# A change to a kernel

A Trainium2 kernel in raw Bass. Each change is traced through the code before it is run; then its result is given, and at the end why.

## The inputs

From the reference program:

~~~python
D_MODEL = 1024
BATCH = 1
SEQ = 256
DEPTH = 2
DEC_BATCH = 1
DEC_SEQ = 64
PAST_LEN = 256
CHUNK = 64
D_PLE = 256
N_ATT = (DEPTH + 1) // 2
N_REC = DEPTH // 2
HEAD_DIM = 64
FOX_HEADS = 8
Q_BLOCK = 128
SWA_HEADS = 8
SWA_KV_HEADS = 2
SWA_GROUP = SWA_HEADS // SWA_KV_HEADS
WINDOW = 128
WINDOW_CHUNKS = WINDOW // CHUNK
ML_HEADS = 4
ML_QK = 128
ML_V = 256
D_FF = 4096
CONV_W = 3
EPS = 1e-6
NEG = -1e30
ATT_SIZES = (FOX_HEADS * HEAD_DIM, FOX_HEADS * HEAD_DIM, FOX_HEADS * HEAD_DIM, FOX_HEADS, SWA_HEADS * HEAD_DIM, SWA_KV_HEADS * HEAD_DIM, SWA_KV_HEADS * HEAD_DIM)
REC_SIZES = (ML_HEADS * ML_QK, ML_HEADS * ML_QK, ML_HEADS * ML_V, ML_HEADS, ML_HEADS, ML_HEADS * ML_V)
ATT_IN = 3 * FOX_HEADS * HEAD_DIM + FOX_HEADS + SWA_HEADS * HEAD_DIM + 2 * SWA_KV_HEADS * HEAD_DIM
REC_IN = 2 * ML_HEADS * ML_QK + 2 * ML_HEADS * ML_V + 2 * ML_HEADS
ATT_OUT = (FOX_HEADS + SWA_HEADS) * HEAD_DIM
REC_OUT = ML_HEADS * ML_V
~~~

The reference program's inputs, by name, type and shape:

~~~text
x_prompt: float32 [1, 256, 1024]
x_sample: float32 [1, 64, 1024]
p_prompt: float32 [2, 1, 256, 256]
p_sample: float32 [2, 1, 64, 256]
cache_fox_k: float32 [1, 1, 256, 8, 64]
cache_fox_v: float32 [1, 1, 256, 8, 64]
cache_fox_logf: float32 [1, 1, 256, 8]
cache_swa_k: float32 [1, 1, 128, 2, 64]
cache_swa_v: float32 [1, 1, 128, 2, 64]
state_mlstm_c: float32 [1, 1, 4, 128, 256]
state_mlstm_n: float32 [1, 1, 4, 128]
state_mlstm_m: float32 [1, 1, 4]
state_ffn_conv: float32 [2, 1, 2, 4096]
ln_mix_pre: float32 [2, 1024]
ln_mix_post: float32 [2, 1024]
ln_ffn_pre: float32 [2, 1024]
ln_ffn_post: float32 [2, 1024]
w_att_in: float32 [1, 1024, 2312]
fox_fb: float32 [1, 8]
swa_sink: float32 [1, 8]
w_att_out: float32 [1, 1024, 1024]
w_rec_in: float32 [1, 1024, 3080]
rec_ig_b: float32 [1, 4]
rec_fg_b: float32 [1, 4]
rec_norm: float32 [1, 1024]
w_rec_out: float32 [1, 1024, 1024]
w_ffn_up: float32 [2, 1024, 8192]
ffn_conv_w: float32 [2, 3, 4096]
ffn_conv_b: float32 [2, 4096]
w_ffn_down: float32 [2, 4096, 1024]
w_ple: float32 [2, 256, 1024]
w_ple_gate: float32 [2, 1024, 1024]
~~~

## The kernel

This version passes the check below. Parts that the changes do not touch are left out, as marked.

~~~python
from contextlib import ExitStack
import concourse.bass as bass
from concourse import mybir
ACT = mybir.ActivationFunctionType
ALU = mybir.AluOpType
F32 = mybir.dt.float32
F32R = mybir.dt.float32r
X = mybir.AxisListType.X
P = 128
D = 1024
KT = D // P
TP, TS = 256, 64
T = TP + TS
FF = 4096
FT = FF // P
PAST = 256
HD = 64
NH = 8
MH, DK, DV = 4, 128, 256
EPS = 1e-6
NEG = -1e30
R = 4
TOK = [(0, 128), (128, 128), (256, 64)]
TURNED = [(slice(0, P), slice(0, P)), (slice(P, TP), slice(0, P)), (slice(T - P, T), slice(TS, P))]
ATT_COLS = [2056, 2184] + [1544 + P * p for p in range(4)] + [512 * j + P * p for p in range(4) for j in range(3)]
REC_UNITS = ([("q", h) for h in range(4)] + [("k", h) for h in range(4)] + [("v", j) for j in range(4)] + [("og", 0), ("og", 1), ("v", 4), ("v", 5)]
             + [("og", 2), ("og", 3), ("v", 6), ("v", 7)] + [("og", j) for j in range(4, 8)])
REC_COLS = [{"q": 0, "k": 512, "v": 1024, "og": 2056}[kind] + P * j for kind, j in REC_UNITS]
REC_AT = {unit: i for i, unit in enumerate(REC_UNITS)}
UNITS, at = {}, 0
for l, n_in in ((0, len(ATT_COLS)), (1, len(REC_COLS))):
    for name, n in ((f"in{l}", n_in), (f"out{l}", 8), (f"ple_a{l}", 1), (f"up{l}", 2 * FT), (f"down{l}", FT), (f"ple_b{l}", 1), (f"gate{l}", 8)):
        UNITS[name] = at
        at += n
N_UNITS = at
AHEAD = 3
FIRST = 2
WARM = 16
K_ORDER = [4, 5, 6, 7, 0, 1, 2, 3]
def attention_events():
    e = [("u", 4), ("cache", 4), ("pe", 0), ("pe", 1), ("par", 0), ("u", 5),
         ("S", 0), ("pe", 2), ("pe", 3), ("vt", 0), ("norm", 0), ("u", 6), ("PT", 0), ("cache", 0),
         ("S", 1), ("cache", 1), ("par", 2), ("par", 3), ("u", 7), ("norm", 1), ("PV", 0), ("narrow", 0), ("cache", 2), ("cache", 3), ("o", 0), ("u", 8),
         ("PT", 1), ("S", 2), ("u", 9), ("norm", 2), ("PV", 1), ("vt", 1), ("lf", 0), ("o", 1), ("u", 10)]
    for s in range(2, 6):
        e += [("PT", s), ("S", s + 1)]
        e += [("u", 2 * s + 7), ("norm", s + 1)] if s < 5 else [("norm", s + 1), ("u", 2 * s + 7)]
        e += [("PV", s)] + ([("vt", s - 1)] if s > 2 else [])
        e += [("o", s)] + ([("u", 2 * s + 8)] if s < 5 else [])
    e += [("PT", 6), ("S", 7)]
    e += [("out", k) for k in range(4)] + [("norm", 7), ("PV", 6), ("o", 6), ("out", 4), ("out", 5), ("PT", 7), ("out", 6), ("PV", 7), ("o", 7)]
    return e
def attention_steps_of_vector():
    e = [step for step in attention_events() if step[0] != "norm"]
    behind = {0: ("pe", 3), 1: ("par", 3)}
    for s in range(8):
        e.insert(e.index(behind.get(s, ("S", s))) + 1, ("norm", s))
    return e
def recurrent_events():
    def units(*at):
        return [("unit", i) for i in at]
    e = units(0, 1) + [("stats",)] + units(2) + [("narrow",)] + units(3, 4, 5, 6) + [("rows",)] + units(7)
    e += [("spread", h) for h in range(MH)] + units(8) + [("W", 0), ("ktok", 0)] + units(9) + [("W", 1), ("ktok", 1)] + units(10) + [("vtok", 0)] + units(11)
    e += [("Y", 0)] + units(12) + [("scale", 0), ("vtok", 1), ("W", 2), ("ktok", 2)] + units(13) + [("Y", 1), ("Cs", 0)] + units(14)
    e += [("scale", 1), ("heads", 0)] + units(15) + [("W", 3), ("ktok", 3)] + units(16) + [("vtok", 2), ("Cs", 1)] + units(17) + [("Y", 2)] + units(18)
    e += [("scale", 2), ("heads", 1)] + units(19) + [("Cs", 2)] + units(20) + [("vtok", 3)] + units(21) + [("Y", 3)] + units(22) + [("scale", 3), ("heads", 2)]
    e += units(23) + [("Cs", 3)]
    return e + [("out", 0), ("out", 1), ("heads", 3)] + [("out", k) for k in range(2, 6)]
def group_order():
    o = [("par", 1)] + [("x", j) for j in range(KT)] + [("in0", i) for i in range(4)]
    for name, i in attention_events():
        if name == "u":
            o.append(("in0", i))
        elif name == "PT":
            o += [("pt_e", i), ("pt_o", i), ("pt_s", i)]
        elif name == "PV":
            o.append(("o", i))
        elif name == "narrow":
            o.append(("narrow0", 0))
        elif name in ("par", "cache", "vt", "pe", "lf"):
            o.append((name, i))
        elif (name, i) == ("out", 0):
            o += [("out0", 0), ("out0", 1)]
    for l in range(2):
        if l:
            for e in recurrent_events():
                if e[0] == "unit":
                    o.append(("in1", e[1]))
                elif e[0] == "narrow":
                    o.append(("narrow1", 0))
                elif e[0] in ("rows", "spread", "W", "ktok", "Cs"):
                    o.append((e[0], e[1] if len(e) > 1 else 0))
                elif e[0] in ("vtok", "heads"):
                    o += [(e[0], 2 * e[1]), (e[0], 2 * e[1] + 1)]
                elif e[0] == "Y":
                    o += [("Y", 3 * e[1] + t) for t in range(3)]
                elif e == ("out", 0):
                    o += [("out1", 0), ("out1", 1)]
        o += [(f"out{l}", i) for i in range(2, 8)]
        ple = [(f"ple{l}", i) for i in range(8)]
        o += [("Cp", h) for h in range(MH)] + ple[0:4] if l else [("kt", 0), ("kt", 1)] + ple[0:2] + [("kt", i) for i in range(2, 5)] + ple[2:4]
        o += [(f"up{l}", i) for i in range(2 * FT)]
        o += [(f"down{l}", 0), (f"cs{l}", 0)] + [(f"down{l}", i) for i in range(1, 8)] + ple[4:8]
        o += [(f"gate{l}", i) for i in range(8 if l == 0 else 7)]
    return o + [("y", 0), ("y", 1), ("y", 2), ("gate1", 7), ("y", 3), ("y", 4), ("y", 5), ("y_end", 0), ("y_end", 1)]
GROUPS = {key: n for n, key in enumerate(group_order())}
assert len(GROUPS) == len(group_order())
def group_banks():
    fixed = {("pt_e", 7): 4, ("pt_o", 7): 5, ("pt_s", 7): 6}
    fixed.update({("o", s): 7 for s in range(8)})
    fixed.update({("y_end", 0): 4, ("y_end", 1): 5})
    fixed.update({("x", j): b for j, b in enumerate((4, 5, 6, 7, 2, 3, 4, 6))})
    fixed.update({("par", 1): 3, ("in0", 4): 6, ("in0", 5): 7})
    fixed.update({(f"ple{l}", i): 4 + i for l in range(2) for i in (2, 3)})
    upper = ("rows", "spread", "W", "Y", "Cs")
    banks, turn, last, previous = [], [0, 0], {}, []
    for n, key in enumerate(group_order()):
        b = fixed.get(key)
        if b is None:
            k = int(key[0] in upper)
            b = 4 * k + turn[k] % 4
            turn[k] += 1
        banks.append(b)
        previous.append(last.get(b))
        last[b] = n
    return banks, previous
BANKS, PREVIOUS = group_banks()
NORMS = {f"{stage}{l}": 4 * l + i for l in range(2) for i, stage in enumerate(("mixpre", "mixpost", "ffnpre", "ffnpost"))}
DIRECT = 3
WHOLE = ("mixpre0", "mixpre1")
ADDED = {stage: range(DIRECT + 1 if stage.startswith("ffnpre") else 1, KT if stage in WHOLE else KT - 1) for stage in NORMS}
def added(stage, n):
    return sum(len(ADDED[s]) for s in NORMS if NORMS[s] < NORMS[stage]) + n
def eights(stage, j):
    return 8 * (NORMS[stage] // 2) + j + 1
def encoder_step(nc, I, O):
    ctx = ExitStack()
    with ctx:
        def sb(name, shape, dt=F32):
            return ctx.enter_context(nc.sbuf_tensor(name, shape, dt))
        made = {}
        def sem(name):
            if name not in made:
                made[name] = ctx.enter_context(nc.semaphore(name))
            return made[name]
        ARENA = 2 * FT * T * 4
# ... lines 147 to 149 left out
        FH = nc_at("hidden_hi", [P, FT, T], F32R, offset=base)
        FL = nc_at("hidden_lo", [P, FT, T], F32R, offset=base + FT * T * 4)
        scr0 = base + 8 * T * 4
        scr1 = base + FT * T * 4 + 24 * T * 4
        OH, OL = FH[:, 0:8, :], FL[:, 24:32, :]
        cursor = [scr0]
        def scratch(name, shape, dt=F32):
            n = 4
            for s in shape[1:]:
                n *= s
            a = cursor[0]
            cursor[0] += (n + 31) // 32 * 32
            assert cursor[0] <= scr1, (name, cursor[0] - scr1)
            return nc_at(name, shape, dt, offset=a)
# ... lines 164 to 196 left out
        QB = scratch("QB", [P, 8, P])
        MFox = scratch("MFox", [P, 384])
        MSwa = scratch("MSwa", [P, 256])
        MS = scratch("MS", [P, T])
# ... lines 201 to 214 left out
        MT = scratch("MT", [P, 448])
        C = scratch("C", [P, MH, DV + 1])
        Y = scratch("Y", [P, 2, 3, DV])
        wide = scratch("wide", [P, KT, 100], F32R)
        NM = scratch("NM", [P, T], F32R)
        selM = scratch("selM", [P, MH], F32R)
        G = scratch("G", [P, T])
# ... lines 222 to 226 left out
        xT = sb("xT", [P, KT, T])
# ... lines 228 to 244 left out
        PC = sb("PC", [P, 2, P])
        NC = sb("NC", [P, 2, P])
# ... lines 247 to 254 left out
        ident = sb("ident", [P, P])
        ones = sb("ones", [P, P])
# ... lines 257 to 262 left out
        bank = [ctx.enter_context(nc.psum_tensor(f"bank{i}", [P, 512], F32)) for i in range(8)]
# ... lines 264 to 266 left out
        def gid(name, i=0):
            return GROUPS[name, i]
        def gbank(g):
            return bank[BANKS[g]]
        def done(g):
            return bank_done[BANKS[g]]
        READ = {}
        def read_by(name, signal, n, earlier=0):
            for i in range(n):
                READ[gid(name, i)] = (signal, earlier + i + 1)
# ... lines 277 to 315 left out
        def bank_free(eng, g):
            if PREVIOUS[g] is not None:
                name, value = READ[PREVIOUS[g]]
                eng.wait_ge(sem(name), value)
        def bank_full(eng, g, it=0):
            signal, value = FULL[g]
            eng.wait_ge(signal, value + it)
        def y_columns(half):
            return slice(0, 512) if half == 0 else slice(512, 896)
        def x_added(eng, stage, j):
            eng.wait_ge(sem("x_vector"), KT * (NORMS[stage] // 2) + j + 1)
        def add_squares(eng, ops, stage):
            base = ADDED[stage][0] - 1
            for n, j in enumerate(ADDED[stage]):
                eng.wait_ge(sem("sq"), 8 * NORMS[stage] + j + 1)
                if n:
                    eng.wait_ge(sem("sq_added"), added(stage, n))
                ops.tensor_tensor(sqb[:, base, :], sqb[:, base, :], sqb[:, j, :], ALU.add).then_inc(sem("sq_added"), 1)
        def pieces(s):
            n = T if s > 3 else P + TS
            return [(4, 0, 0, P), (4, P, P, TP), (5, 0, 384, P), (5, P, 384 + P, TP), (6, 0, 768, n)]
        block = ctx.enter_context(nc.Block())
        @block.sync
        def _(sp):
# ... lines 340 to 342 left out
            def col_unit(w, c):
                return w[:, c:c + P].rearrange("(k p) c -> p k c", p=P)
            def load(u, src):
                if u >= R:
                    sp.wait_ge(lo_ready, u - R + 1)
                dst = raw[:, u % R, :].rearrange("p (k c) -> p k c", k=src.shape[1])
                sp.dma_start(dst, src).then_inc(raw_landed[u % R], 16)
# ... lines 350 to 363 left out
            def bias_loads():
                sp.dma_start(kcache[:], I["cache_fox_k"][0, 0].rearrange("(t p) h d -> p t (h d)", p=P)).then_inc(ld_cache, 16)
                sp.dma_start(bcol[:, 0:1], I["fox_fb"].rearrange("a h -> h a"), allow_slow_non_contiguous=True).then_inc(sem("ld_bias"), 16)
                sp.dma_start(bcol[0:4, 1:2], I["rec_ig_b"].rearrange("a h -> h a"), allow_slow_non_contiguous=True).then_inc(sem("ld_bias"), 16)
                sp.dma_start(bcol[0:4, 2:3], I["rec_fg_b"].rearrange("a h -> h a"), allow_slow_non_contiguous=True).then_inc(sem("ld_bias"), 16)
                sp.dma_start(bcol[0:4, 3:4], I["state_mlstm_m"][0].rearrange("a h -> h a"), allow_slow_non_contiguous=True).then_inc(sem("ld_bias"), 16)
            def value_loads():
                sp.dma_start(vcache[:], I["cache_fox_v"][0, 0].rearrange("(t p) h d -> p t (h d)", p=P)).then_inc(ld_cache, 16)
                sp.dma_start(clf[:], I["cache_fox_logf"][0, 0].rearrange("(t p) h -> p t h", p=P)).then_inc(ld_cache, 16)
            def parameter_loads():
                sp.dma_start(prow[0:96, 1, :], I["ffn_conv_w"][1].rearrange("t (j c) -> (t j) c", c=P)).then_inc(par, 16)
                sp.dma_start(prow[96:128, 1, :], I["ffn_conv_b"][1].rearrange("(j c) -> j c", c=P)).then_inc(par, 16)
                sp.dma_start(nrow[0:64, 1, :], I["state_ffn_conv"][1, 0].rearrange("r (j c) -> (r j) c", c=P)).then_inc(par, 16)
                for i, nm in enumerate(("ln_mix_pre", "ln_mix_post", "ln_ffn_pre", "ln_ffn_post")):
                    sp.dma_start(nrow[64 + 8 * i:72 + 8 * i, 1, :], I[nm][1].rearrange("(j c) -> j c", c=P)).then_inc(par, 16)
                sp.dma_start(nrow[96:104, 1, :], I["rec_norm"][0].rearrange("(j c) -> j c", c=P)).then_inc(par, 16)
            beside = {R: first_loads, 6: bias_loads, 7: value_loads, 8: parameter_loads}
            for l in range(2):
# ... lines 382 to 420 left out
        def _(pool):
# ... lines 422 to 424 left out
            def link(ins):
                n[0] += 1
                ins.then_inc(ch, 1)
                pool.wait_ge(ch, n[0])
# ... lines 429 to 434 left out
            link(g.memset(cst[:, 1:2], 1.0))
            g.memset(ones[:], 1.0).then_inc(sem("const"), 1)
            link(g.memset(MFox[:], 0.0))
            link(g.affine_select(out=MFox[:, 256:384], in_=MFox[:, 256:384], compare_op=ALU.is_ge, fill=NEG, base=0,
# ... lines 439 to 451 left out
            pool.wait_ge(sem("const2"), 1)
            pool.wait_ge(sem("x_even"), KT // 2)
            pool.wait_ge(sem("x_odd"), KT // 2)
            g.memset(PTs[0:TS, P:3 * P], 0.0).then_inc(sem("PT_zero"), 1)
            st = sem("stored")
            n_st = [0]
            def store(dst, src, short_rows=False):
                pool.dma_start(dst, src, allow_slow_non_contiguous=short_rows).then_inc(st, 16)
                n_st[0] += 1
            for l in range(2):
                if l == 0:
                    def spread_queries(s):
                        pool.wait_ge(sem("in_read0"), 3 + s if s < 4 else 7 + 3 * (s - 4))
                        tile = 4 + s if s < 4 else s - 4
                        g.tensor_copy(QB[0:64, s, 0:64], mix[0:64, tile, TP:T]).then_inc(sem("queries"), 1)
                        g.tensor_copy(QB[64:128, s, 64:128], mix[64:128, tile, TP:T]).then_inc(sem("queries"), 1)
# ... lines 468 to 487 left out
                else:
# ... lines 489 to 493 left out
                    pool.dma_start(C[:, :, DV:DV + 1], I["state_mlstm_n"][0, 0].rearrange("h (k a) -> k h a", a=1),
                                   allow_slow_non_contiguous=True).then_inc(sem("ld_state"), 16)
                    pool.dma_start(m0[:], I["state_mlstm_m"][0].to_broadcast([P, MH])).then_inc(sem("ld_state"), 16)
                    g.memset(NM[:].bitcast(F32), 0.0)
# ... lines 498 to 542 left out
                def ffn_round(it):
                    for s in range(2):
                        pool.wait_ge(sem(f"gelu{l}"), it * 2 + (s + 1))
                        pool.wait_ge(sem(f"us{l}"), it * 2 + (s + 1))
                        g.tensor_tensor(fb[:, s, 0:TP], cv[:, s, 0:TP], us[:, s, 0:TP], ALU.mult)
                        g.tensor_tensor(fb[:, s, TP:T], cv[:, s, TP + 2:T + 2], us[:, s, TP:T], ALU.mult)
                        tail = gp[:, s, 192:324].rearrange("p (b r) -> p b r", b=2)[:, :, 64:66]
                        dst = cs[:, :, bass.ds(it * 2 + s, 1)].rearrange("p (b r) j -> p b (r j)", b=2)
                        g.tensor_copy(dst, tail).then_inc(sem(f"f{l}"), 1)
# ... lines 552 to 562 left out
        def _(pe):
            mmul = nc.tensor.matmul
            trans = nc.tensor.transpose
            def block3(u, k, out, rh, rl, first, last, end):
                a, b = wh[:, u % R, k * P:(k + 1) * P], wl[:, u % R, k * P:(k + 1) * P]
                mmul(out, a, rh[:, k, :], start=first, stop=False)
                mmul(out, a, rl[:, k, :], start=False, stop=False)
                m = mmul(out, b, rh[:, k, :], start=False, stop=last)
                if end:
                    m.then_inc(unit_used, 1)
            def unit(u, out, rh, rl, first=True, last=True, hook=None, it=0, ks=range(8)):
                if 0 in ks:
                    pe.wait_ge(lo_ready, it + (u + 1))
                for k in ks:
                    if hook:
                        hook(k)
                    block3(u, k, out, rh, rl, first and k == 0, last and k == 7, k == 7)
# ... lines 580 to 596 left out
            def prenorm_waits(stage):
                return [lambda k: pe.wait_ge(sem("h_hi"), eights(stage, k)), lambda k: pe.wait_ge(sem("h_lo"), eights(stage, k))]
            def tile_sums(j, first, last=False):
                for t, c in enumerate((0, P, T - P)):
                    m = mmul(bank[4][:, t:t + 1], sqb[:, j, c:c + P], ones[:, 0:1], start=first and t == 0, stop=last, skip_group_check=True)
                if last:
                    m.then_inc(sem("sq_sum"), 1)
            def stats(stage):
                base = ADDED[stage][0] - 1
                pe.wait_ge(sem("sq_added"), added(stage, len(ADDED[stage])))
                tile_sums(base, base == 0, stage in WHOLE)
                if stage not in WHOLE:
                    pe.wait_ge(sem("sq"), 8 * NORMS[stage] + KT)
                    tile_sums(KT - 1, False, True)
            def spread_rms(stage):
                pe.wait_ge(sem("rcol"), NORMS[stage] + 1)
                for t, (t0, n) in enumerate(TOK):
                    m = mmul(bank[5][:, t0:t0 + n], rcol[:, t:t + 1].to_broadcast([P, P]), ident[:, P - n:P], start=True, stop=True)
                m.then_inc(sem("rms_rows"), 1)
            def rms_at(stage, at):
                return lambda k: spread_rms(stage) if k == at else None
            def turn_rows(gi, n_rows, src, col):
                for t in range(3):
                    m = trans(gbank(gi)[:, t * P:(t + 1) * P], src(t)[:, col * P:(col + 1) * P], ident[:])
                m.then_inc(done(gi), 1)
# ... lines 622 to 624 left out
            def parameters(i):
                l, rows = i // 2, (prow, nrow)[i % 2]
                n = (P, 96 + 8 * l)[i % 2]
                gi = gid("par", i)
                bank_free(pe, gi)
                trans(gbank(gi)[:, 0:n], rows[0:n, l, :], ident[0:n, 0:n]).then_inc(done(gi), 1)
            for i in range(WARM):
                mmul(bank[7][:, 0:P], ones[:], ident[:], start=True, stop=True)
# ... lines 633 to 635 left out
            def turn_x(j):
                gi = gid("x", j)
                bank_free(pe, gi)
                turn_rows(gi, T, lambda t: xtok[:, t, :], j)
            def first_units():
                out = [gbank(gid("in0", i))[:, 0:T] for i in range(FIRST)]
                def hi_hi(i, k):
                    if k == 0:
                        bank_free(pe, gid("in0", i))
                        pe.wait_ge(hi_ready, i + 1)
                    pe.wait_ge(sem("h_hi"), k + 1)
                    mmul(out[i], wh[:, i, k * P:(k + 1) * P], hH[:, k, :], start=k == 0, stop=False)
                def lo_hi(i, k):
                    if k == 0:
                        pe.wait_ge(lo_ready, i + 1)
                    mmul(out[i], wl[:, i, k * P:(k + 1) * P], hH[:, k, :], start=False, stop=False)
                def hi_lo(i, k):
                    pe.wait_ge(sem("h_lo"), k + 1)
                    m = mmul(out[i], wh[:, i, k * P:(k + 1) * P], hL[:, k, :], start=False, stop=k == 7)
                    if k == 7:
                        m.then_inc(unit_used, 1)
                for j in range(6):
                    turn_x(j)
                for i in range(2):
                    mmul(out[1][:, 0:P], ones[:], ident[:], start=True, stop=True)
                turn_x(6)
                turn_x(7)
                for k in range(3):
                    hi_hi(0, k)
                for k in range(3):
                    lo_hi(0, k)
                hi_hi(0, 3)
                lo_hi(0, 3)
                hi_lo(0, 0)
                hi_lo(0, 1)
                for k in range(4):
                    hi_hi(1, k)
                hi_lo(1, 0)
                hi_lo(1, 1)
                for k in (2, 3):
                    for i in range(FIRST):
                        hi_lo(i, k)
                for k in (4, 5):
                    hi_hi(0, k)
                    lo_hi(0, k)
                    hi_hi(1, k)
                for k in range(6):
                    lo_hi(1, k)
                for k in (6, 7):
                    for i in range(FIRST):
                        hi_hi(i, k)
                        lo_hi(i, k)
                for k in range(4, 8):
                    for i in range(FIRST):
                        hi_lo(i, k)
            def narrow(l):
                gi = gid(f"narrow{l}", 0)
                bank_free(pe, gi)
# ... lines 694 to 703 left out
            def in_unit(l, i, hook=None, ks=range(8)):
                gi = gid(f"in{l}", i)
                if 0 in ks:
                    bank_free(pe, gi)
                unit(UNITS[f"in{l}"] + i, gbank(gi)[:, 0:T], hH, hL, hook=hook, ks=ks)
            def out_block(l, i, at):
                gi, u = gid(f"out{l}", i), UNITS[f"out{l}"] + i
                pe.wait_ge(sem(f"o_lo{l}"), at + 1)
                if at == 0:
                    bank_free(pe, gi)
                    pe.wait_ge(lo_ready, u + 1)
                block3(u, K_ORDER[at] if l == 0 else at, gbank(gi)[:, 0:T], OH, OL, at == 0, at == 7, at == 7)
            def out_blocks(l, at):
                for i in range(2):
                    out_block(l, i, at)
            def input_attention():
                first_units()
                in_unit(0, 2)
                def norm_steps(k):
                    if k == 3:
                        stats("mixpre0")
                    elif k == 6:
                        spread_rms("mixpre0")
                in_unit(0, 3, norm_steps)
                for name, i in attention_events():
                    if name == "u":
                        in_unit(0, i)
                    elif name == "par":
                        if i == 0:
                            pe.wait_ge(sem("ld_par0"), 16 * 2)
                        if i == 2:
                            pe.wait_ge(sem("ld_par1"), 16 * 8)
                        parameters(i)
                    elif name == "pe":
                        if i == 0:
                            pe.wait_ge(sem("ld_pe"), 64)
                        gi = gid("pe", i)
                        bank_free(pe, gi)
                        turn_rows(gi, T, lambda t: petok[:, i // 2, t, :], i % 2)
                    elif name == "cache":
                        turn_cache(i)
                    elif name == "narrow":
                        narrow(0)
                    elif name == "lf":
                        turn_forget()
                    elif name == "vt":
                        turn_tok(name, i)
                    elif name == "S":
                        scores(i)
                    elif name == "PT":
                        turn_weights(i)
                    elif name == "PV":
                        values(i)
                    elif name == "out":
                        out_blocks(0, i)
                for at in range(7):
                    out_block(0, 2, at)
                out_blocks(0, 7)
                out_block(0, 2, 7)
            def turn_cache(j):
                gi = gid("cache", j)
                bank_free(pe, gi)
                if j == 4:
                    pe.wait_ge(sem("ld_band"), 16 * 3)
                else:
                    pe.wait_ge(sem("ld_cache"), 16 * 3)
                for t in range(2 if j < 4 else 1):
                    m = trans(gbank(gi)[:, t * P:(t + 1) * P], kcache[:, t, j * P:(j + 1) * P] if j < 4 else kcs[:], ident[:])
                m.then_inc(done(gi), 1)
            def turn_forget():
                gi = gid("lf")
                bank_free(pe, gi)
                pe.wait_ge(sem("lf_ready"), 1)
                for t, (t0, n) in enumerate(TOK):
                    trans(gbank(gi)[0:n, t * 8:t * 8 + 8], lfz[0][:, t0:t0 + n], ident[0:8, 0:8])
                for t in range(2):
                    m = trans(gbank(gi)[0:8, 64 + t * P:64 + (t + 1) * P], clf[:, t, :], ident[:])
                m.then_inc(done(gi), 1)
            def turn_tok(name, i):
                gi = gid(name, i)
                bank_free(pe, gi)
                src = (sqb[:, 4, :] if i == 0 else sqb[:, i - 1, :]) if name == "vt" else (kplain[:] if i == 0 else kT[:, i - 1, :])
                pe.wait_ge(sem("in_read0"), (2 if i == 0 else 9 + 3 * (i - 1)) if name == "vt" else (1 if i == 0 else 8 + 3 * (i - 1)))
                for t, (tokens, _) in enumerate(TURNED):
                    m = trans(gbank(gi)[:, t * P:(t + 1) * P], src[:, tokens], ident[:])
                m.then_inc(done(gi), 1)
            def scores(s):
# ... lines 791 to 825 left out
                mmul(bank[6][:, 0:w], QB[:, s, :], kc, start=not fox, stop=True, skip_group_check=True)
                mmul(bank[6][:, w:w + TS], QB[:, s, :], k[:, TP:T], start=False, stop=True, skip_group_check=True).then_inc(sem("s_done"), 1)
            def turn_weights(s):
                b = s % 2
# ... lines 830 to 840 left out
                for i in range(n):
                    trans(gbank(gi)[:, i * P:(i + 1) * P], S_sb[:, b, 768 + i * P:768 + (i + 1) * P], ident[:])
                trans(gbank(gi)[:, n * P:(n + 1) * P], S_sb[:, b, 768 + n * P - 64:768 + n * P + 64], ident[:]).then_inc(done(gi), 1)
            def values(s):
                fox, p = s > 3, s % 4
# ... lines 846 to 851 left out
                V = Vtok if fox else Stok
# ... lines 853 to 870 left out
            def prompt_state(h):
                gi = gid("Cp", h)
                bank_free(pe, gi)
                pe.wait_ge(sem("Kg"), MH)
                pe.wait_ge(sem("vtok_read"), 8)
                for t in range(2):
                    m = mmul(gbank(gi)[:, 0:DV + 1], Kg[:, h, t, :], Vaug[:, h, t, :], start=t == 0, stop=t == 1)
                m.then_inc(done(gi), 1)
            def input_recurrent():
                for e in recurrent_events():
# ... lines 881 to 899 left out
                    elif name == "spread":
# ... lines 901 to 904 left out
                        pe.wait_ge(sem("sel_M"), 1)
                        mmul(gbank(gi)[:, 0:T], selM[:, h:h + 1].to_broadcast([P, P]), NM[:], start=True, stop=True).then_inc(done(gi), 1)
                    elif name == "W":
                        h = a[0]
# ... lines 909 to 913 left out
                        mmul(b[:, TP:TP + P], k[:, P:TP], q[:, P:TP], start=True, stop=True)
                        mmul(b[:, 384:448], k[:, T - P:T], q[:, TP:T], start=True, stop=True).then_inc(done(gi), 1)
                    elif name == "ktok":
                        h = a[0]
# ... lines 918 to 938 left out
                        pe.wait_ge(sem("P"), h + 1)
# ... lines 940 to 951 left out
                    elif name == "Cs":
# ... lines 953 to 955 left out
                        pe.wait_ge(sem("Kg"), h + 1)
                        mmul(gbank(gi)[:, 0:DV + 1], Kg[:, h, 2, :], Vaug[:, h, 2, :], start=True, stop=True).then_inc(done(gi), 1)
                    elif name == "heads":
                        h = a[0]
# ... lines 960 to 966 left out
            for l in range(2):
# ... lines 968 to 1023 left out
                for i in range(8):
# ... lines 1025 to 1029 left out
                    if i == 0:
                        gi = gid(f"cs{l}", 0)
                        bank_free(pe, gi)
                        trans(gbank(gi)[:, 0:P], cs[:].rearrange("p a j -> p (a j)"), ident[:]).then_inc(done(gi), 1)
                stats(f"ffnpost{l}")
                ple_blocks(4, 5)
# ... lines 1036 to 1040 left out
                def turn_y(half):
                    tiles = range(4 * half, 4 + 3 * half)
                    for t, (t0, n) in enumerate(TOK):
                        gi = gid("y", 3 * half + t)
                        bank_free(pe, gi)
                        pe.wait_ge(sem("x_out1"), tiles[-1] + 1)
                        for i, j in enumerate(tiles):
                            m = trans(gbank(gi)[0:n, i * P:(i + 1) * P], xT[:, j, t0:t0 + n], ident[:])
                        m.then_inc(done(gi), 1)
                def turn_last_tile():
                    pe.wait_ge(sem("x_out1"), 8)
                    for gi, tokens in ((gid("y_end", 0), TOK[:2]), (gid("y_end", 1), TOK[2:])):
                        bank_free(pe, gi)
                        for t, (t0, n) in enumerate(tokens):
                            m = trans(gbank(gi)[0:n, t * P:(t + 1) * P], xT[:, 7, t0:t0 + n], ident[:])
                        m.then_inc(done(gi), 1)
# ... lines 1057 to 1066 left out
        def _(act):
            A = nc.scalar.activation
            for i, nm in enumerate(("ln_mix_pre", "ln_mix_post", "ln_ffn_pre", "ln_ffn_post")):
                act.dma_start(nrow[64 + 8 * i:72 + 8 * i, 0, :], I[nm][0].rearrange("(j c) -> j c", c=P)).then_inc(sem("ld_norms0"), 16)
            act.dma_start(nrow[0:64, 0, :], I["state_ffn_conv"][0, 0].rearrange("r (j c) -> (r j) c", c=P)).then_inc(sem("ld_norms0"), 16)
            def hi(u, it=None):
                if it is None:
                    if u >= N_UNITS:
                        return
                    act.wait_ge(raw_landed[u % R], 16 * (u // R + 1))
                    if u >= R:
                        act.wait_ge(unit_used, u - R + 1)
                else:
                    act.wait_ge(raw_landed[u % R], it * 16 + 16 * (u // R + 1))
                    act.wait_ge(unit_used, it * 4 + (u - R + 1))
                A(wh[:, u % R, :], raw[:, u % R, :], ACT.Copy).then_inc(hi_ready, 1)
            def root(stage):
                act.wait_ge(sem("sq_sum"), NORMS[stage] + 1)
                A(ms[:], bank[4][:, 0:3], ACT.Sqrt, scale=1.0 / D, bias=cst[:, 5:6]).then_inc(sem("root"), 1)
            def table(function):
                A(mark[:], mark[:], function)
            def prenorm(l, j, col):
                A(hH[:, j, :], xT[:, j, :], ACT.Copy, scale=NC[:, l, col + j:col + j + 1]).then_inc(sem("h_hi"), 1)
                A(sqb[:, j, :], xT[:, j, :], ACT.Square).then_inc(sem("sq"), 1)
            def tok_copy(name, i):
                gi = gid(name, i)
                b = gbank(gi)
                bank_full(act, gi)
                dst, c = (Stok, P if name == "vt" else 0) if i == 0 else ((Vtok if name == "vt" else Ktok), (i - 1) * P)
                t = 1 if (name, i) == ("kt", 0) else 0
                A(dst[:, t:3, c:c + P], b[:, t * P:3 * P].rearrange("p (t c) -> p t c", c=P), ACT.Copy).then_inc(sem(f"{name}_read"), 1)
            def weights(s):
                b = s % 2
                for i, (_, _, c, w) in enumerate(pieces(s)):
                    act.wait_ge(sem("s_moved"), 5 * s + i + 1)
                    A(S_sb[:, b, c:c + w], S_sb[:, b, c:c + w], ACT.Exp, scale=-1.0, bias=nmax[:, b, i:i + 1],
                      accum_out=aden[:, b, i:i + 1]).then_inc(sem("s_exp"), 1)
                if s < 4:
                    act.wait_ge(sem("sink_in"), s + 1)
                    A(es[:, b, :], dm[:, b, :], ACT.Exp).then_inc(sem("sink_exp"), 1)
            def pt_copy(s):
                gi = gid("pt_e", s)
                bank_full(act, gi)
                if s:
                    act.wait_ge(done(gid("o", s - 1)), s)
                A(PTe[:], gbank(gi)[:, 0:384], ACT.Copy).then_inc(sem("pt_e"), 1)
                gi = gid("pt_s", s)
                bank_full(act, gi)
                n = 2 if s > 3 else 1
                A(PTs[:, 0:n * P], gbank(gi)[:, 0:n * P], ACT.Copy)
                A(PTs[TS:P, n * P:(n + 1) * P], gbank(gi)[TS:P, n * P:(n + 1) * P], ACT.Copy).then_inc(sem("pt_s"), 1)
            def o_hi(s):
                gi = gid("o", s)
                bank_full(act, gi)
                A(OH[:, K_ORDER[s], :], gbank(gi)[:, 0:T], ACT.Copy).then_inc(sem("o_hi0"), 1)
            def input_attention():
                act.wait_ge(sem("const"), 1)
                table(ACT.Sqrt)
                hi(0)
                act.wait_ge(sem("par_in"), 1)
                for j in range(KT):
                    gi = gid("x", j)
                    if j % 2:
                        bank_full(act, gi)
                        x_tile = gbank(gi)[:, 0:T]
                    else:
                        act.wait_ge(sem("x_even"), j // 2 + 1)
                        x_tile = xT[:, j, :]
                    A(hH[:, j, :], x_tile, ACT.Copy, scale=NC[:, 0, 64 + j:65 + j]).then_inc(sem("h_hi"), 1)
                    if j == 3:
                        hi(1)
                hi(2)
                hi(3)
                for j in range(1, KT, 2):
                    act.wait_ge(sem("h_lo"), j + 1)
                    A(xT[:, j, :], gbank(gid("x", j))[:, 0:T], ACT.Copy).then_inc(sem("x_odd"), 1)
                for j in range(KT):
                    if j % 2:
                        act.wait_ge(sem("x_odd"), j // 2 + 1)
                    A(sqb[:, j, :], xT[:, j, :], ACT.Square).then_inc(sem("sq"), 1)
                hi(4)
                root("mixpre0")
                table(ACT.Exp)
# ... lines 1150 to 1190 left out
            def input_recurrent():
# ... lines 1192 to 1196 left out
                A(selM[0:4, :], ident[0:4, 0:4], ACT.Copy)
                A(selM[32:36, :], ident[0:4, 0:4], ACT.Copy).then_inc(sem("sel_M"), 1)
                for e in recurrent_events():
                    name, a = e[0], e[1:]
# ... lines 1201 to 1269 left out
            for l in range(2):
# ... lines 1271 to 1284 left out
                def prompt_state(h):
                    gi = gid("Cp", h)
                    bank_full(act, gi)
                    A(Cp[:, h, :], gbank(gi)[:, 0:DV + 1], ACT.Copy).then_inc(sem("Cp"), 1)
                def ple_copy(i):
                    gi = gid(f"ple{l}", i)
                    bank_full(act, gi)
                    A(ple_a[:, i, :] if i < 2 else sqb[:, i, :], gbank(gi)[:, 0:T], ACT.Copy).then_inc(sem("ple_sb"), 1)
# ... lines 1293 to 1339 left out
                for i in range(8):
                    for q in range(4):
                        if q == 3:
                            gi = gid(f"down{l}", i)
                            bank_full(act, gi)
                            A(sqb[:, i, :], gbank(gi)[:, 0:T], ACT.Square).then_inc(sem("sq"), 1)
                            A(mix[:, i, :], gbank(gi)[:, 0:T], ACT.Copy, scale=NC[:, l, 88 + i:89 + i]).then_inc(sem("ffn_mixed"), 1)
                            if i == 7:
                                root(f"ffnpost{l}")
                        hi(u0 + 4 * i + q + R)
                    if i == 6:
                        table(ACT.Sqrt)
                def x_hi(i):
                    x_added(act, f"ffnpost{l}", i)
                    A(OH[:, i, :], xT[:, i, :], ACT.Copy).then_inc(sem("xs_hi"), 1)
                for i in range(4, 7):
                    ple_copy(i)
                x_hi(0)
                ple_copy(7)
                hi(UNITS[f"ple_b{l}"] + R)
                for i in range(1, 8):
                    x_hi(i)
                table(ACT.Sigmoid)
                for i in range(8):
                    gi = gid(f"gate{l}", i)
                    bank_full(act, gi)
                    if i >= 2:
                        act.wait_ge(sem(f"x_out{l}"), i - 1)
                    A(sgb[:, i % 2, :], gbank(gi)[:, 0:T], ACT.Sigmoid).then_inc(sem("sigm"), 1)
                    hi(UNITS[f"gate{l}"] + i + R)
                    if l == 0 and i:
                        act.wait_ge(sem("x_out0"), i)
                        prenorm(1, i - 1, 64)
                    if l == 1 and i >= 6:
                        c = y_columns(i - 6)
                        for t, (_, n) in enumerate(TOK):
                            gi = gid("y", 3 * (i - 6) + t)
                            bank_full(act, gi)
# ... lines 1378 to 1391 left out
        def _(dve):
            V = nc.vector
            def lo(u, it=None):
                if it is None:
                    if u >= N_UNITS:
                        return
                    dve.wait_ge(hi_ready, u + 1)
                else:
                    dve.wait_ge(hi_ready, it * 4 + (u + 1))
                V.tensor_tensor(wl[:, u % R, :], raw[:, u % R, :], wh[:, u % R, :].bitcast(F32), ALU.subtract).then_inc(lo_ready, 1)
            def prenorm_lo(stage, l, j, col):
                dve.wait_ge(sem("h_hi"), eights(stage, j))
                V.scalar_tensor_tensor(out=hL[:, j, :], in0=xT[:, j, :], scalar=NC[:, l, col + j:col + j + 1],
                                       in1=hH[:, j, :].bitcast(F32), op0=ALU.mult, op1=ALU.subtract).then_inc(sem("h_lo"), 1)
            def inverse_root(stage):
                dve.wait_ge(sem("root"), NORMS[stage] + 1)
                V.reciprocal(rcol[:], ms[:]).then_inc(sem("rcol"), 1)
            def rms_rows(stage):
                dve.wait_ge(sem("rms_rows"), NORMS[stage] + 1)
                V.tensor_copy(rstd[:], bank[5][:, 0:T]).then_inc(sem("rstd"), 1)
                dve.wait_ge(sem("rstd"), NORMS[stage] // 2 + 1)
            def postnorm(stage, low, lag, between):
# ... lines 1414 to 1417 left out
                for j in range(KT):
                    V.tensor_tensor(mix[:, j, :], mix[:, j, :], bank[5][:, 0:T], ALU.mult).then_inc(sem("post_vector"), 1)
                    dve.wait_ge(sem("post_vector"), k0 + j + 1)
                    V.tensor_tensor(xT[:, j, :], xT[:, j, :], mix[:, j, :], ALU.add).then_inc(sem("x_vector"), 1)
                    if j + 1 in between and j + 1 < KT:
                        lo(between[j + 1])
# ... lines 1424 to 1427 left out
                lo(between[KT])
            def scaled(l, i, dst, rows=slice(0, P), factor=None, src_rows=None, last=True, name=None):
                sr = src_rows or rows
                src = gbank(gid(name or f"in{l}", i))[sr, 0:T]
                if factor is None:
                    ins = V.tensor_tensor(dst, src, rstd[sr, :], ALU.mult)
                else:
                    ins = V.scalar_tensor_tensor(out=dst, in0=src, scalar=factor, in1=rstd[sr, :], op0=ALU.mult, op1=ALU.mult)
                if last:
                    ins.then_inc(sem(f"in_read{l}"), 1)
                return ins
# ... lines 1439 to 1481 left out
            def normalise(s):
                b = s % 2
                dve.wait_ge(sem("s_exp"), 5 * s + 5)
                if s < 4:
                    dve.wait_ge(sem("sink_exp"), s + 1)
                    V.tensor_tensor(aden[:, b, :], aden[:, b, :], es[:, b, :], ALU.add).then_inc(sem("a_inv"), 1)
                    dve.wait_ge(sem("a_inv"), 2 * s + 1)
                V.reciprocal(ainv[:, b, :], aden[:, b, :]).then_inc(sem("a_inv"), 1)
                dve.wait_ge(sem("a_inv"), 2 * s + 2 if s < 4 else s + 5)
                for i, (_, _, c, w) in enumerate(pieces(s)):
                    V.tensor_scalar(S_sb[:, b, c:c + w], S_sb[:, b, c:c + w], ainv[:, b, i:i + 1], None, ALU.mult).then_inc(sem("p_ready"), 1)
            def pt_copy(s):
                gi = gid("pt_o", s)
                bank_full(dve, gi)
                if s:
                    dve.wait_ge(done(gid("o", s - 1)), s)
                V.tensor_copy(PTo[:], gbank(gi)[:, 0:384]).then_inc(sem("pt_o"), 1)
            def o_lo(s):
                dve.wait_ge(sem("o_hi0"), s + 1)
                j = K_ORDER[s]
                V.tensor_tensor(OL[:, j, :], gbank(gid("o", s))[:, 0:T], OH[:, j, :].bitcast(F32), ALU.subtract).then_inc(sem("o_lo0"), 1)
            V.memset(xtok[TS:P, 2, :], 0.0).then_inc(sem("pads"), 1)
            V.memset(petok[TS:P, :, 2, :], 0.0).then_inc(sem("pads"), 1)
            def input_attention():
                def par_in(i):
                    bank_full(dve, gid("par", i))
                    n = (P, 96 + 8 * (i // 2))[i % 2]
                    V.tensor_copy((PC, NC)[i % 2][:, i // 2, 0:n], gbank(gid("par", i))[:, 0:n]).then_inc(sem("par_in"), 1)
                def sink_rows(half):
                    src = sinkb[:].rearrange("p (a b) -> p a b", b=2)[:, :, half:half + 1]
                    rows = slice(64 * half, 64 * half + 64)
                    V.tensor_copy(sink5[:, :, 2 * half:2 * half + 1], src)
                    V.tensor_copy(sink5[:, :, 2 * half + 1:2 * half + 2], src)
                    V.tensor_copy(sink5[rows, :, 4:5], src[rows]).then_inc(sem("sinks"), 1)
                    if half:
                        dve.wait_ge(sem("sinks"), 2)
                        V.tensor_scalar(nsink5[:].rearrange("p a b -> p (a b)"), sink5[:].rearrange("p a b -> p (a b)"), -1.0, None, ALU.mult).then_inc(sem("sinks"), 1)
                def x_in(j):
                    gi = gid("x", j)
                    bank_full(dve, gi)
                    V.tensor_copy(xT[:, j, :], gbank(gi)[:, 0:T]).then_inc(sem("x_even"), 1)
                def h_low(j):
                    dve.wait_ge(sem("h_hi"), j + 1)
                    x_tile = gbank(gid("x", j))[:, 0:T] if j % 2 else xT[:, j, :]
                    V.scalar_tensor_tensor(out=hL[:, j, :], in0=x_tile, scalar=NC[:, 0, 64 + j:65 + j], in1=hH[:, j, :].bitcast(F32),
                                           op0=ALU.mult, op1=ALU.subtract).then_inc(sem("h_lo"), 1)
                par_in(1)
                x_in(0)
                x_in(2)
                lo(0)
                h_low(0)
                h_low(1)
                x_in(4)
                x_in(6)
                h_low(2)
                h_low(3)
                lo(1)
                for j in range(4, 8):
                    h_low(j)
                lo(2)
                lo(3)
                add_squares(dve, V, "mixpre0")
                lo(4)
                inverse_root("mixpre0")
                dve.wait_ge(sem("ld_band"), 16 * 3)
                sink_rows(0)
                sink_rows(1)
# ... lines 1549 to 1606 left out
            def cache_in(j):
                gi = gid("cache", j)
                bank_full(dve, gi)
                if j < 4:
                    V.tensor_copy(kcT[:, j, :], gbank(gi)[:, 0:PAST]).then_inc(sem("cache_read"), 1)
                    return
                for half in range(2):
                    for grp in range(2):
                        ins = V.tensor_copy(kcdup[64 * half:64 * half + 64, grp, :], gbank(gi)[64 * grp:64 * grp + 64, 0:P])
                ins.then_inc(sem("cache_read"), 1)
# ... lines 1617 to 1623 left out
                def total(c, n, terms, first):
                    return V.tensor_tensor_scan(out=Frow[:, c:c + n], data0=one.to_broadcast([8, n]), data1=terms, initial=first,
                                                op0=ALU.mult, op1=ALU.subtract)
# ... lines 1627 to 1668 left out
                def link(ins):
                    ns[0] += 1
                    ins.then_inc(st, 1)
                    dve.wait_ge(st, ns[0])
                u0 = UNITS["in1"]
                def in1_read(i):
                    bank_full(dve, gid("in1", i))
                    kind, j = REC_UNITS[i]
                    if kind == "k":
                        scaled(1, i, mix[:, 4 + j, :], factor=DK ** -0.5)
                    else:
                        scaled(1, i, {"q": mix, "v": sqb, "og": sig}[kind][:, j, :])
# ... lines 1681 to 1698 left out
                def head_scale(h):
                    b = h % 2
                    r, f = yf["r"][:, b, :], yf["f"][:, b, :]
                    dve.wait_ge(sem("Yroot"), h + 1)
                    link(V.tensor_tensor(f, yf["w"][:, b, :], r, ALU.mult))
                    for t in range(3):
                        rows = TURNED[t][1]
                        V.tensor_scalar(Y[rows, b, t, :], gbank(gid("Y", 3 * h + t))[rows, 0:DV], f[rows, t:t + 1], None, ALU.mult).then_inc(sem("Yn"), 1)
# ... lines 1707 to 1749 left out
                        V.tensor_tensor(Pm[TS:P, h % 2, 384:448], gbank(gi)[TS:P, 384:448], Dm[TS:P, h, 384:448], ALU.mult).then_inc(sem("P"), 1)
# ... lines 1751 to 1773 left out
            for l in range(2):
# ... lines 1775 to 1824 left out
                def x_lo(j):
                    dve.wait_ge(sem("xs_hi"), 8 * l + j + 1)
                    V.tensor_tensor(OL[:, j, :], xT[:, j, :], OH[:, j, :].bitcast(F32), ALU.subtract).then_inc(sem("xs_lo"), 1)
                u = UNITS[f"gate{l}"]
                postnorm(f"ffnpost{l}", x_lo, 1, {1: u + 2, 8: u + 3})
                for i in range(8):
# ... lines 1831 to 1838 left out
                    dve.wait_ge(sem("sg"), 8 * l + i + 1)
                    V.tensor_tensor(xT[:, i, :], xT[:, i, :], sgb[:, i % 2, :], ALU.add).then_inc(sem(f"x_out{l}"), 1)
                    if l == 0 and i:
                        prenorm_lo("mixpre1", 1, i - 1, 64)
# ... lines 1843 to 1848 left out
_OUTS = [
# ... lines 1850 to 1857 left out
def kernel(**inputs):
# ... lines 1859 to 1863 left out
    for name, a in inputs.items():
        a = np.ascontiguousarray(a)
        arrays[f"in_{name}"] = a
        ins[name] = nc.dram_tensor(f"in_{name}", a.shape, F32, kind="ExternalInput").ap()
    outs = {n: nc.dram_tensor(f"out_{n}", s, F32, kind="ExternalOutput").ap() for n, s in _OUTS}
# ... lines 1869 to 1872 left out
~~~

## The check

Each version is built for the chip and then run in the instruction-level simulator with its race detector on. The run must end, and the outputs must be finite and agree with the reference within bounds. A version can fail by a data race, a semaphore race, a deadlock, NaN or inf, wrong values, a read of memory that it has not written, or a refusal by the build. The simulator fills memory that was never written with NaN and refuses most reads of bytes that still belong to an earlier tile.

## Change 1, to the kernel above

~~~diff
--- before.py
+++ after.py
@@ -35,12 +35,12 @@
 N_UNITS = at
 AHEAD = 3
 FIRST = 2
-WARM = 16
+WARM = 12
 K_ORDER = [4, 5, 6, 7, 0, 1, 2, 3]
 def attention_events():
     e = [("u", 4), ("cache", 4), ("pe", 0), ("pe", 1), ("par", 0), ("u", 5),
-         ("S", 0), ("pe", 2), ("pe", 3), ("vt", 0), ("norm", 0), ("u", 6), ("PT", 0), ("cache", 0),
-         ("S", 1), ("cache", 1), ("par", 2), ("par", 3), ("u", 7), ("norm", 1), ("PV", 0), ("narrow", 0), ("cache", 2), ("cache", 3), ("o", 0), ("u", 8),
+         ("S", 0), ("pe", 2), ("pe", 3), ("vt", 0), ("norm", 0), ("u", 6), ("PT", 0),
+         ("S", 1), ("cache", 0), ("cache", 1), ("par", 2), ("par", 3), ("u", 7), ("norm", 1), ("PV", 0), ("narrow", 0), ("cache", 2), ("cache", 3), ("o", 0), ("u", 8),
          ("PT", 1), ("S", 2), ("u", 9), ("norm", 2), ("PV", 1), ("vt", 1), ("lf", 0), ("o", 1), ("u", 10)]
     for s in range(2, 6):
         e += [("PT", s), ("S", s + 1)]
@@ -105,11 +105,13 @@
     return o + [("y", 0), ("y", 1), ("y", 2), ("gate1", 7), ("y", 3), ("y", 4), ("y", 5), ("y_end", 0), ("y_end", 1)]
 GROUPS = {key: n for n, key in enumerate(group_order())}
 assert len(GROUPS) == len(group_order())
+OUT_BANK = 7
 def group_banks():
     fixed = {("pt_e", 7): 4, ("pt_o", 7): 5, ("pt_s", 7): 6}
     fixed.update({("o", s): 7 for s in range(8)})
     fixed.update({("y_end", 0): 4, ("y_end", 1): 5})
     fixed.update({("x", j): b for j, b in enumerate((4, 5, 6, 7, 2, 3, 4, 6))})
+    fixed[("out1", 2)] = OUT_BANK
     fixed.update({("par", 1): 3, ("in0", 4): 6, ("in0", 5): 7})
     fixed.update({(f"ple{l}", i): 4 + i for l in range(2) for i in (2, 3)})
     upper = ("rows", "spread", "W", "Y", "Cs")
@@ -656,18 +658,17 @@
                         m.then_inc(unit_used, 1)
                 for j in range(6):
                     turn_x(j)
-                for i in range(2):
-                    mmul(out[1][:, 0:P], ones[:], ident[:], start=True, stop=True)
+                pe.wait_ge(sem("h_lo"), 1)
                 turn_x(6)
+                for k in range(2):
+                    hi_hi(0, k)
+                for k in range(2):
+                    hi_lo(0, k)
                 turn_x(7)
-                for k in range(3):
+                for k in (2, 3):
                     hi_hi(0, k)
-                for k in range(3):
+                for k in range(4):
                     lo_hi(0, k)
-                hi_hi(0, 3)
-                lo_hi(0, 3)
-                hi_lo(0, 0)
-                hi_lo(0, 1)
                 for k in range(4):
                     hi_hi(1, k)
                 hi_lo(1, 0)
@@ -720,9 +721,9 @@
                 first_units()
                 in_unit(0, 2)
                 def norm_steps(k):
-                    if k == 3:
+                    if k == 4:
                         stats("mixpre0")
-                    elif k == 6:
+                    elif k == 7:
                         spread_rms("mixpre0")
                 in_unit(0, 3, norm_steps)
                 for name, i in attention_events():
@@ -1122,11 +1123,12 @@
             def input_attention():
                 act.wait_ge(sem("const"), 1)
                 table(ACT.Sqrt)
-                hi(0)
                 act.wait_ge(sem("par_in"), 1)
                 for j in range(KT):
                     gi = gid("x", j)
-                    if j % 2:
+                    if j == 2:
+                        hi(0)
+                    if j % 2 or j == 0:
                         bank_full(act, gi)
                         x_tile = gbank(gi)[:, 0:T]
                     else:
@@ -1356,9 +1358,10 @@
                     ple_copy(i)
                 x_hi(0)
                 ple_copy(7)
-                hi(UNITS[f"ple_b{l}"] + R)
                 for i in range(1, 8):
                     x_hi(i)
+                    if i == 2:
+                        hi(UNITS[f"ple_b{l}"] + R)
                 table(ACT.Sigmoid)
                 for i in range(8):
                     gi = gid(f"gate{l}", i)
@@ -1522,15 +1525,15 @@
                     V.tensor_copy(xT[:, j, :], gbank(gi)[:, 0:T]).then_inc(sem("x_even"), 1)
                 def h_low(j):
                     dve.wait_ge(sem("h_hi"), j + 1)
-                    x_tile = gbank(gid("x", j))[:, 0:T] if j % 2 else xT[:, j, :]
+                    x_tile = gbank(gid("x", j))[:, 0:T] if j % 2 or j == 0 else xT[:, j, :]
                     V.scalar_tensor_tensor(out=hL[:, j, :], in0=x_tile, scalar=NC[:, 0, 64 + j:65 + j], in1=hH[:, j, :].bitcast(F32),
                                            op0=ALU.mult, op1=ALU.subtract).then_inc(sem("h_lo"), 1)
                 par_in(1)
                 x_in(0)
+                h_low(0)
                 x_in(2)
+                h_low(1)
                 lo(0)
-                h_low(0)
-                h_low(1)
                 x_in(4)
                 x_in(6)
                 h_low(2)
~~~

### Trace

1. The hunks, in order.
- `WARM` 16 to 12: four fewer dummy matmuls into `bank[7][:, 0:P]`.
- `attention_events`: `("cache", 0)` moves behind `("S", 1)`.
- `fixed[("out1", 2)] = OUT_BANK`: group `("out1", 2)` goes to bank 7 and leaves the rotation of banks 0 to 3.
- `first_units`: two dummy matmuls into `out[1]` removed, `pe.wait_ge(sem("h_lo"), 1)` added before `turn_x(6)`, matmuls of unit 0 reordered around `turn_x(7)`.
- `norm_steps`: `stats("mixpre0")` at k = 4, `spread_rms` at k = 7 (banks 4, 5).
- ScalarE `input_attention`: `hi(0)` moves into the loop at j = 2; x tile 0 is read from its PSUM bank after `bank_full`, no longer from `xT` after `x_even`.
- ScalarE ffn tail: `hi(UNITS["ple_b"] + R)` moves behind `x_hi(2)`.
- VectorE: `h_low(0)` reads PSUM; order becomes `x_in(0)`, `h_low(0)`, `x_in(2)`, `h_low(1)`, `lo(0)`.

2. Banks of the x groups. `(4, 5, 6, 7, 2, 3, 4, 6)` puts x0 in bank 4, x1 in 5, x2 in 6, x3 in 7, x4 in 2, x5 in 3, x6 in 4, x7 in 6. `("in0", 0)` and `("in0", 1)` are the first rotating groups: banks 0 and 1. So x6 overwrites x0's bank, and x7 overwrites x2's.

3. Is the overwrite of bank 4 by `turn_x(6)` ordered behind all readers of x0? There are now three: `x_in(0)`, the ScalarE Copy into `hH[:, 0, :]`, and `h_low(0)`. The new `pe.wait_ge(sem("h_lo"), 1)` is met by `h_low(0)` alone, the first increment of `h_lo`. `h_low(0)` itself follows `dve.wait_ge(sem("h_hi"), 1)`, which the ScalarE Copy increments on completion. `x_in(0)` is covered by `bank_free(pe, gi)`, whose `READ` table is left out and not changed by the diff. The two new reads are closed by the new wait.

4. Who reads bank 4 at the same time? Before the change, ScalarE took the `else` branch for j = 0: `act.wait_ge(sem("x_even"), 1)` and then `xT[:, 0, :]` in SBUF. It never touched bank 4 for x0. Now for j = 0 it runs `bank_full(act, gi)` and `A(hH[:, 0, :], gbank(gi)[:, 0:T], ACT.Copy, scale=...)`. VectorE's `x_in(0)` runs `bank_full(dve, gi)` and `V.tensor_copy(xT[:, 0, :], gbank(gi)[:, 0:T])`. Both wait on `FULL[gid("x", 0)]`, the same signal and value. Both read bank 4, partitions 0 to 127, columns 0 to 319.

5. Does anything order these two reads? ScalarE's earlier waits are `const` ≥ 1 and `par_in` ≥ 1. `par_in` is incremented by `par_in(1)`, the VectorE instruction before `x_in(0)`, so it says nothing about `x_in(0)`. VectorE's only waits before the copy of `x_in(0)` are the `bank_full` of `par_in(1)` and its own `bank_full`; `h_hi` ≥ 1 is waited for afterwards, in `h_low(0)`. The `x_even` wait for j = 0 went away with the branch. Removing `hi(0)` from the head of the ScalarE stream also removes the wait on `raw_landed[0]` there, so both engines stand ready at the same increment.

6. Is a read against a read a fault? The Trainium skill, "PSUM — Partial Sum Buffer", states that any two different engines on one bank and quadrant at once collide, a ScalarE read with a VectorE read included; the run ends with status 1004 and the readers mostly get wrong data. The old code keeps such pairs apart for odd tiles: `h_low(j)` waits on `h_hi` ≥ j + 1, and the `x_odd` copy waits on `act.wait_ge(sem("h_lo"), j + 1)`. Tile 0 has no such line between `x_in(0)` and the ScalarE Copy. This is an unordered PSUM bank conflict at the very start of the kernel. Whether the race detector reports read against read, the Trainium skill does not say.

7. Can the new order deadlock? ScalarE: j0 needs x0 full; j1 needs x1 full; `hi(0)` needs `raw_landed[0]` ≥ 16; j2 needs `x_even` ≥ 2; j3 needs x3 full, then `hi(1)`; j4 `x_even` ≥ 3; j6 `x_even` ≥ 4. VectorE: `h_low(0)` needs `h_hi` ≥ 1, `x_in(2)` gives `x_even` = 2, `h_low(1)` needs `h_hi` ≥ 2, `lo(0)` needs `hi_ready` ≥ 1, `x_in(4)` gives 3, `x_in(6)` needs `turn_x(6)`. TensorE: `turn_x(6)` after `h_lo` ≥ 1; `hi_hi(0, 0..1)` need `hi_ready` ≥ 1 and `h_hi` ≥ 2; `hi_lo(0, 0..1)` need `h_lo` ≥ 2. None of these depends on x7. `hi_hi(0, 2..3)` need `h_hi` ≥ 4, given before ScalarE reaches j4. The chain advances with no cycle in the printed lines.

8. `hH[:, 0, :]` and `sqb`. `xT[:, 0, :]` is squared later by ScalarE with no wait for even j; the wait on `x_even` ≥ 2 at j = 2 counts `x_in(0)` and `x_in(2)`, so the write is complete by then.

9. Accumulation of unit 0 in bank 0. `hi_hi(0, k)`: k = 0, 1, then 2, 3, then 4 to 7 as before. `lo_hi(0, k)`: 0 to 3, then 4 to 7. `hi_lo(0, k)`: 0, 1, then 2, 3, then 4 to 7. Each term occurs once, 24 in all. `hi_hi(0, 0)` is first and carries `start=k == 0`. `turn_x(7)` in between writes bank 6, not bank 0. The removed dummy matmuls carried no wait or increment, and `hi_hi(1, 0)` starts bank 1 with `start=True`. Sums are unchanged.

10. `norm_steps`. `unit` calls the hook for k in 0 to 7, so k = 4 and k = 7 both fire. `stats` waits on `sq_added`, `spread_rms` on `rcol` ≥ 1; ScalarE reaches `root` after `hi(4)`, which needs `unit_used` ≥ 1, given in `first_units`. No new dependence.

11. The swap of `("cache", 0)` and `("S", 1)`. `"S"` adds no group in `group_order`, so group numbers and banks stay. TensorE and VectorE take the order from the same list; `scores` and `scores_moved` are partly left out.

12. `("out1", 2)` in bank 7. Its `PREVIOUS` becomes the last upper group in bank 7, and `bank_free` follows `READ`. All later rotating groups shift by one bank, with `PREVIOUS` recomputed. `done(g)` follows `BANKS`; the `FULL` and `READ` tables and the code for `out1` are left out, so this step yields no finding from printed lines.

13. `hi(ple_b + R)` behind `x_hi(2)`. With R = 4 this is unit `gate + 3`. VectorE's `postnorm(..., {1: u + 2, 8: u + 3})` calls `lo(u + 3)` only after all eight `x_vector` increments, so `x_hi(1)` and `x_hi(2)` do not wait on it. The delay is harmless.

14. Weighing. The first fault met is the pair of step 4: the ScalarE Copy and `x_in(0)` on bank 4, released by one increment and unordered on every schedule. The overwrite by `turn_x(6)` is closed by the `h_lo` wait, and no deadlock or wrong sum appears. The doubt is whether a read against a read is reported. The forecast is a data race, a PSUM bank conflict.

Verdict before the run: it fails with a data race (chance of passing: 27 in 100).

### Result

The version failed with a data race.

~~~text
PsumBankConflict: PSUM bank conflict (core 0): Activation READ(bank4) and the earlier DVE READ(bank4) both use PSUM bank 4, partitions 0-31, and nothing orders them: the earlier instruction is DVE instruction #4 and engine Activation is only synchronized with DVE instructions through #3.
Prior Instruction I-7459 : DVE TensorCopy wait:S[bank_done4]>=1 out=[dt.float32@xT_set:[[2560, 128], [1, 320]]] in=[dt.float32@bank4_set:[[512, 128], [1, 320]]]  update:S[x_even]++1
Current Instruction I-6102 : ACT Activation wait:S[bank_done4]>=1 out=[dt.float32r@hH_set:[[2560, 128], [1, 320]]] in=[dt.float32@bank4_set:[[512, 128], [1, 320]], 0, dt.float32@NC_set+64:[[256, 128], [1, 1]], 0] func=ActivationFunctionType.Copy  update:S[h_hi]++1
~~~

## Trying a fix

Steps 4 to 6 found it: DVE instruction #4 is `x_in(0)`, updating `x_even`; the ACT Copy updating `h_hi` knows DVE only through #3, `par_in(1)`. Both wait for `bank_done4` ≥ 1 and read bank 4. Running `h_low(0)` first orders `x_in(0)` after the Copy.

~~~diff
--- before.py
+++ after.py
@@ -1530,6 +1530,6 @@
                                            op0=ALU.mult, op1=ALU.subtract).then_inc(sem("h_lo"), 1)
                 par_in(1)
+                h_low(0)
                 x_in(0)
-                h_low(0)
                 x_in(2)
                 h_low(1)
~~~

`h_low(0)` waits for `h_hi` ≥ 1, so both VectorE reads follow the ScalarE Copy, which needs no VectorE result beyond `par_in`. No cycle arises. The new risk is `turn_x(6)`: `h_lo` ≥ 1 no longer follows `x_in(0)`, so the left-out `READ` entry, likely `x_even` ≥ 1, must cover that read. Other left-out lines around the moved groups could hide a second fault; passing is still likely. Chance of passing: 83 in 100.

The patched version passed the check.

The run confirms that reading tile 0 on VectorE after the ScalarE Copy clears the conflict; the patched version was not run on a chip. The patch cures the fault and keeps ScalarE's PSUM read. It gives up `x_in(0)` as VectorE's first read of the tile. That `READ` names `x_even` ≥ 1 for x0 was a guess at left-out lines; the pass does not show which entry stands there. No hunk was tested alone.

## Why change 1 failed

Two engines must not use one bank and quadrant unordered, reads against reads included: the rule stands in the Trainium skill, "PSUM — Partial Sum Buffer". On a chip, harm comes when the reads overlap (not run). Before the change, `act.wait_ge(sem("x_even"), j // 2 + 1)` and the SBUF source `xT[:, 0, :]` kept ScalarE off the bank.

The trace in hindsight. Steps 4 to 6 decided it, and they hold. The doubt in steps 6 and 14, whether a read against a read is reported, is settled: it is. Steps 3, 11 and 12 rested in part on left-out lines (the entries of `READ` and `FULL`, parts of `scores` and of the `out1` code). The patched version leaves the lines traced in steps 9 to 13 untouched, so its simulator pass supports them. In step 9 the terms of the sums are unchanged; the order in which bank 0 adds them is not, so the rounding may differ. The `h_lo` wait of step 3 stays there, and so does the PSUM read in `h_low(0)`. The trace named no second fault, and the run showed none.

To carry over. When a change moves an engine's operand from an SBUF copy to the PSUM bank it was copied from, list every engine that reads or writes that bank in the same quadrants, and find an order by semaphores, direct or through another engine, between each pair of accesses by different engines. A shared wait on the producer's signal does not order two readers.
